# A change to a kernel

A Trainium2 kernel in raw Bass. Each change is traced through the code before it is run; then its result is given, and at the end why.

## The inputs

From the reference program:

~~~python
D_MODEL = 1024
BATCH = 1
SEQ = 256
DEPTH = 2
GRID_W = 64
CTX_LEN = 256
N_MIXERS = 2
N_SUB = 3
D_FF = 2816
MACARON_W = 0.5
NORM_EPS = 1e-6
GDN_DK = 128
GDN_DV = 128
GDN_HEADS = D_MODEL // GDN_DV
GDN_CONV = 5
GDN_CHUNK = 64
GDN_IN = 4 * D_MODEL + 4 * GDN_HEADS
DIFF_HD = 64
DIFF_VD = 2 * DIFF_HD
DIFF_HEADS = D_MODEL // DIFF_VD
DIFF_IN = 3 * D_MODEL
Q_BLOCK = 128
ROPE_BASE = 10000.0
N_GDN = (DEPTH + 1) // 2
N_DIFF = DEPTH // 2
kernel_name = 'hybrid_gdn_diffattn_macaron_dit'
F32 = jnp.float32
_drawn_inputs = setup_inputs
def setup_inputs(seed: int = 0) -> dict:
    key = jax.random.key(seed)
    ks = jax.random.split(key, 24)
    nrm = jax.random.normal
    D = D_MODEL
    dt = jnp.exp(jax.random.uniform(ks[12], (N_GDN, 2, GDN_HEADS), F32, math.log(1e-3), math.log(1e-1)))
    return {
        'x': nrm(ks[0], (BATCH, SEQ, D), F32),
        'c': nrm(ks[1], (BATCH, D), F32),
        'ctx': nrm(ks[2], (BATCH, CTX_LEN, D), F32),
        'c_ctx': nrm(ks[3], (D,), F32),
        'w_mod': nrm(ks[4], (DEPTH, D, N_SUB * 3 * D), F32) * (0.5 * D ** -0.5),
        'b_mod': nrm(ks[5], (DEPTH, N_SUB * 3 * D), F32) * 0.02,
        'norm_pre': 1.0 + 0.02 * nrm(ks[6], (DEPTH, N_SUB, D), F32),
        'norm_post': 1.0 + 0.02 * nrm(ks[7], (DEPTH, N_SUB, D), F32),
        'ffn_w_in': nrm(ks[8], (DEPTH, 2, D, 2 * D_FF), F32) * D ** -0.5,
        'ffn_w_out': nrm(ks[9], (DEPTH, 2, D_FF, D), F32) * D_FF ** -0.5,
        'gdn_w_in': nrm(ks[10], (N_GDN, D, GDN_IN), F32) * D ** -0.5,
        'gdn_conv': nrm(ks[11], (N_GDN, GDN_CONV, 3 * D), F32) * GDN_CONV ** -0.5,
        'gdn_A_log': jnp.log(jax.random.uniform(ks[13], (N_GDN, 2, GDN_HEADS), F32, 1.0, 16.0)),
        'gdn_dt_bias': dt + jnp.log(-jnp.expm1(-dt)),
        'gdn_o_gain': 1.0 + 0.02 * nrm(ks[14], (N_GDN, GDN_DV), F32),
        'gdn_w_out': nrm(ks[15], (N_GDN, D, D), F32) * D ** -0.5,
        'diff_w_in': nrm(ks[16], (N_DIFF, D, DIFF_IN), F32) * D ** -0.5,
        'diff_lambda': nrm(ks[17], (N_DIFF, 4, DIFF_HD), F32) * 0.1,
        'diff_subln': 1.0 + 0.02 * nrm(ks[18], (N_DIFF, DIFF_VD), F32),
        'diff_w_out': nrm(ks[19], (N_DIFF, D, D), F32) * D ** -0.5,
    }
def setup_inputs(seed=0):
    import zlib
    import numpy as np
    out = dict(_drawn_inputs(seed))
    spreads = {}
    factors = {'norm_pre': 4.066,
     'norm_post': 5.508,
     'gdn_o_gain': 8.0,
     'diff_lambda': 5.719,
     'diff_subln': 8.0}
    for name, (base, spread) in spreads.items():
        noise = np.random.default_rng([zlib.crc32(name.encode()), seed]).standard_normal(out[name].shape)
        drawn = base * np.exp(spread * noise) if base else spread * noise
        out[name] = __import__('jax').numpy.asarray(drawn.astype(out[name].dtype))
    for name, factor in factors.items():
        out[name] = (out[name] * factor).astype(out[name].dtype)
    return out
~~~

## The kernel

This version passes the check below. Parts that the changes do not touch are left out, as marked.

~~~python
import math
from contextlib import ExitStack, contextmanager
import numpy as np
import concourse.bass as bass
from concourse import mybir
F32 = mybir.dt.float32
ALU = mybir.AluOpType
ACT = mybir.ActivationFunctionType
AX_X = mybir.AxisListType.X
ds = bass.ds
P = 128
D = 1024
KC = D // P
LAT = 256
CTX = 256
TOK = CTX + LAT
DFF = 2816
FC = DFF // P
# ... lines 19 to 21 left out
TAPS = 5
# ... lines 23 to 25 left out
NC = TOK // P
# ... lines 27 to 35 left out
MSLOTS = 4
MVEC = DEPTH * NSUB * 3
ROWS = {"norms": 96, "conv": 3 * KC * TAPS, "b_mod0": 72, "b_mod1": 72, "cond": 18}
# ... lines 39 to 41 left out
FAST = [0, 2, 3]
AHEAD = 4
N_SUMS = 7
MOD_FIRST = 2
# ... lines 46 to 48 left out
def post_event(n, v):
    return 2 * n + (1 - v) if n < 4 else n + 4
def pre_event(n, v):
    return 2 * n + (1 - v) if n < 5 else 10
# ... lines 53 to 81 left out
    at, places = 0, {}
# ... lines 83 to 86 left out
class Steps:
# ... lines 88 to 96 left out
    def loop(self, count, stride):
        with self.eng.Fori(0, count) as i:
            before = self.n
            self.i, self.stride = i, stride
            yield i
# ... lines 102 to 108 stand in the diff
 prod1_done prod2_done prod3_done prod4_done prod5_done prod6_done prod7_done
 p1_copied u2_copied u4_copied gate1_done gate2_done
 c11_added c21_added c22_added act1_done act2_done sums_made w_sums_made
 out_squared ssq_added post_sum post_rooted post_recip post_root y_scaled
 x_squared x_summed pre_sum pre_rooted pre_recip pre_root h_scaled h_ready
# ... lines 114 to 118 left out
 below_done row_packed rows_ready rows_spread blocks_done base_done
 first_turned first_copied p1_done p1_masked y_done y_updated t_turned t_copied
 v_turned v_scaled k_turned k_copied v_fixed
 ks_done r_done w_done vs_done vo_done s_done s_updated o_done o_scaled o_turned
# ... lines 123 to 129 stand in the diff
                    diff_w_in, diff_lambda, diff_subln, diff_w_out, consts, out):
    places, n_const = constant_places()
    unit0, group0 = [], []
    u = g = 0
# ... lines 134 to 139 left out
    with ExitStack() as ctx:
        def sb(name, shape):
            return ctx.enter_context(nc.sbuf_tensor(name, shape, F32))
        S = {name: ctx.enter_context(nc.semaphore(name)) for name in SEMAPHORES}
        w_landed = [ctx.enter_context(nc.semaphore(f"w_landed{i}")) for i in range(SLOTS)]
        m_landed = [ctx.enter_context(nc.semaphore(f"m_landed{i}")) for i in range(MSLOTS)]
        bank = ctx.enter_context(nc.psum_tensor("bank", [P, 8, 512], F32))
        cst = sb("cst", [P, n_const])
        xs = sb("xs", [P, KC, TOK])
        hs = sb("hs", [P, KC, TOK])
# ... lines 150 to 158 left out
        rt = sb("rt", [P, 8])
        lamv = sb("lamv", [P, 8])
# ... lines 161 to 180 left out
        ident, ones = k_("ident"), k_("ones")
        flat_big = big[:, :, :].rearrange("p a b -> p (a b)")
# ... lines 183 to 271 left out
        ch = [slice(t * P, (t + 1) * P) for t in range(NC)]
        n_lev = len(LEVELS)
        rows_of = [slice(0, HALF), slice(HALF, P)]
        def half_of(t, i):
            return slice(t * P + i * HALF, t * P + (i + 1) * HALF)
        def packed_half(t):
            return slice(t * HALF, (t + 1) * HALF)
        def rounds(one_round):
            def head(i):
                return i if 0 <= i < HEADS else None
            for i in range(1, HEADS + 3):
                one_round(head(i), head(i - 1), head(i - 2), head(i - 3))
        def in_blocks(a):
# ... lines 285 to 291 stand in the diff
        conv_col = prm[:, names.index("conv"), :]
        cond_col = prm[:, names.index("cond"), :]
        side = [slice(CTX, TOK), slice(0, CTX)]
        block = ctx.enter_context(nc.Block())
# ... lines 296 to 301 left out
        a11, a12 = even(hs[:, :, 0:CTX]), odd(hs[:, :, 0:CTX])
        a21, a22 = even(hs[:, :, CTX:TOK]), odd(hs[:, :, CTX:TOK])
# ... lines 304 to 308 left out
        def _(sp):
            sp.dma_start(cst[:, 0:2 * P], consts[:, 0:2 * P]).then_inc(S["consts_landed"], 16)
# ... lines 311 to 317 left out
                (rows_in[8:16, 4, :], c_ctx.rearrange("(c p) -> c p", p=P)),
                (rows_in[16:17, 4, :], gdn_o_gain),
                (rows_in[17:18, 4, :], diff_subln),
            ]
# ... lines 322 to 334 stand in the diff
                             ).then_inc(w_landed[s % SLOTS], 16)
            for n, (kind, l, j) in enumerate(SUBS):
                u = unit0[n]
                if kind == "ffn":
                    w_in, w_out = ffn_w_in[l, j // 2], ffn_w_out[l, j // 2]
                    with sp.Fori(0, FC // 4) as it:
# ... lines 341 to 346 left out
                    with sp.Fori(0, KC // 4) as it:
                        for r in range(4):
                            load(w_out, uo + it * 4 + r, uo + r, FC, P, it * 512 + r * P)
                    if n == 0:
                        sp.wait_ge(S["act2_done"], FC)
                        sp.dma_start(cst[:, 2 * P:], consts[:, 2 * P:]).then_inc(S["consts_landed"], 16)
# ... lines 353 to 355 left out
                else:
                    w_in, w_out = (gdn_w_in[0], gdn_w_out[0]) if kind == "gdn" else (diff_w_in[0], diff_w_out[0])
                    parts = [0, D, 2 * D, 3 * D] if kind == "gdn" else [D, 0, 2 * D]
                    uo = u
                    for i, at in enumerate(parts):
                        for r in range(4):
                            load(w_in, uo, uo, KC, 256, at + r * 256)
                            uo += 1
                        if kind == "gdn" and i == 0:
                            load(w_in, uo, uo, KC, 4 * HEADS, 4 * D)
# ... lines 366 to 374 stand in the diff
                with pool.Fori(0, 9) as v:
                    for k in range(KC):
                        pool.wait_ge(S["mod_taken"], l * 9 * KC + v * KC + k + 1)
                        pool.dma_start(mring[:, k % MSLOTS, :], w_mod[l, k * P:(k + 1) * P, ds(v * D, D)]
                                       ).then_inc(m_landed[k % MSLOTS], 16)
# ... lines 380 to 416 left out
            pool.wait_ge(S["consts_landed"], 32)
# ... lines 418 to 422 left out
            def k_fix(n, par):
                nc.gpsimd.tensor_copy(kall[par][:, 0:CTX].unsqueeze(1), big[:, ds(n + KC, 1), 0:CTX]).then_inc(S["k_fixed"], 1)
# ... lines 425 to 444 left out
        def _(pe):
            mm = nc.tensor.matmul
            turn = nc.tensor.transpose
            pe.wait_ge(S["consts_landed"], 16)
# ... lines 449 to 462 stand in the diff
                    pe.wait_ge(S["m_rows_copied"], i + 1)
                for q in range(4):
                    last = mm(bank[32 * q:32 * q + 2, 4, 0:256], cond[:, k, :],
                              mring[:, k % MSLOTS, q * 256:(q + 1) * 256], start=(k == 0), stop=(k == KC - 1))
                last.then_inc(S["mod_taken"], 1)
            def mod_turn(i):
                pe.wait_ge(S["m_rows_copied"], i + 2)
                turn(bank[:, 5, 0:P], mrow[:, 0:P], ident)
                turn(bank[:, 5, P:2 * P], mrow[:, P:2 * P], ident).then_inc(S["m_turned"], 1)
# ... lines 472 to 474 left out
            def group(g, r, w, rhs, cols=TOK, rows=P, starts=False, ready=None):
                pe.wait_ge(S["acc_freed"], g + 1)
                n_k = w.shape[1]
                for k in range(n_k):
# ... lines 479 to 481 left out
                    if k == 0 and starts:
                        last.then_inc(S["unit_started"], 1)
                last.then_inc(S["acc_done"], 1)
            def post_sum(e):
                pe.wait_ge(S["out_squared"], e * KC + KC)
                pe.wait_ge(S["ssq_added"], (e + 1) * (KC - 1))
                pe.wait_ge(S["x_updated"], KC + 4 * e)
                at = (e % 2) * LAT if e < 8 else LAT
                for t in range(2):
                    last = mm(bank[:, 6, t:t + 1], ssq[:, at + t * P:at + (t + 1) * P], ones[:, 0:1], start=True, stop=True)
                last.then_inc(S["post_sum"], 1)
            def pre_sum(p):
                pe.wait_ge(S["x_summed"], (p + 1) * 3)
                pe.wait_ge(S["h_scaled"], p * 4)
                for t in range(2):
                    for a in range(2):
                        last = mm(bank[:, 7, t:t + 1], ssx[:, a, t * P:(t + 1) * P], ones[:, 0:1], start=(a == 0), stop=(a == 1))
                last.then_inc(S["pre_sum"], 1)
            def post_spread(e):
                pe.wait_ge(S["post_recip"], e + 1)
                for t in range(2):
                    last = mm(bank[:, 6, LAT + t * P:LAT + (t + 1) * P], rt[:, 2 + t:3 + t].to_broadcast([P, P]), ident,
                              start=True, stop=True)
                last.then_inc(S["post_root"], 1)
            def pre_spread(p):
                pe.wait_ge(S["pre_recip"], p + 1)
                for t in range(2):
                    last = mm(bank[:, 7, LAT + t * P:LAT + (t + 1) * P], rt[:, 6 + t:7 + t].to_broadcast([P, P]), ident,
                              start=True, stop=True)
# ... lines 511 to 524 stand in the diff
                    for k in range(4):
                        mod_unit(i, 4 * half + k)
                def first_four():
                    e = post_event(n - 1, 0)
                    p = pre_event(n, 0)
                    def half(q, cols, v):
                        g = g0 + q
                        w = slot(u0 + q // 2, KC, 256)[:, :, (q % 2) * P:(q % 2 + 1) * P]
                        for k in range(KC):
                            if q == 0:
                                pe.wait_ge(S["h_ready"], pre_event(n, v) * KC + k + 1)
                            last = mm(bank[:, g % 4, cols], w[:, k, :], hs[:, k, cols], start=(k == 0), stop=(k == KC - 1),
                                      skip_group_check=True)
                            if k == 0 and (v, q) in ((1, 0), (0, 2)):
                                last.then_inc(S["unit_started"], 1)
# ... lines 540 to 544 left out
                    for q in range(4):
                        if q % 2 == 0:
                            unit_wait(u0 + q // 2, u0 + q // 2)
                        pe.wait_ge(S["acc_freed"], g0 + q + 1)
# ... lines 549 to 552 left out
                    for q in range(4):
                        half(q, side[0], 0).then_inc(S["acc_done"], 1)
                if n in FAST:
# ... lines 556 to 567 left out
                    def ahead_p1(j):
                        if j % 2 == 0:
                            unit_wait(u0 + j, u0 + j)
                        pe.wait_ge(S["acc_freed"], g0 + j + 1)
                        b11 = weights(u0 + j // 2 * 2)[0]
                        product(j, b11, j % 2, a11, True, first="unit_started" if j == 0 else None,
                                need=(lambda k: pe.wait_ge(S["h_ready"], pre_event(n, 1) * KC + 2 * k + 1)) if j == 0 else None
                                ).then_inc(S["prod1_done"], 1)
                    def ahead_p2(j, between=None):
                        pe.wait_ge(S["p1_copied"], before + j + 1)
                        if j == 0:
                            pe.wait_ge(S["h_ready"], (pre_event(n, 1) + 1) * KC)
# ... lines 580 to 618 left out
                    def last_two(j, c, freed):
# ... lines 620 to 625 left out
                        product(z, t4w[c // 2], jj, a22, False, first="unit_started" if freed else None).then_inc(S["prod4_done"], 1)
# ... lines 627 to 666 left out
                    uo, go = u0 + FC, g0
                    def out_group(at, q, v, cols):
                        g = go + at * KC + q
                        r = at * 4 + q
                        if at:
                            starts, unit = q > 0, uo + r
                        else:
                            starts, unit = q < 5, uo + q
                        unit_wait(unit, unit)
                        pe.wait_ge(S["acc_freed"], g + 1)
                        if at == 0 and q == 0:
                            pe.wait_ge(S["act1_done"], before + FC - 1)
                        if at == 0 and q == 3:
                            pe.wait_ge(S["c21_added"], before + FC)
                        if at == 1 and q == 0:
                            pe.wait_ge(S["act2_done"], before + FC)
                        w = slot(unit, FC, P)
                        for k in range(FC):
                            if at == 0 and q == 0 and k == FC - 1:
                                pe.wait_ge(S["act1_done"], before + FC)
                            last = mm(bank[:, g % 4, 0:LAT], w[:, k, :], big[:, k, cols], start=(k == 0), stop=(k == FC - 1))
                            if k == 0 and starts:
                                last.then_inc(S["unit_started"], 1)
                        last.then_inc(S["acc_done"], 1)
                if n == 5:
                    cols = slice(0, LAT)
                    def pair(i, a, fresh=False):
                        for v in range(2):
                            s = u0 + a + v
                            unit_wait(u0 + i * 2 + v, s)
                            for jj in range(2):
                                pe.wait_ge(S["acc_freed"], g0 + i * 4 + (4 if jj else 2))
                                w = slot(s, KC, 256)
                                for k in range(KC):
                                    if fresh and v == 0 and jj == 0:
                                        pe.wait_ge(S["h_ready"], pre_event(n, 0) * KC + k + 1)
                                    last = mm(bank[:, (g0 + 2 * v + jj) % 4, cols], w[:, k, jj * P:(jj + 1) * P],
                                              hs[:, k, side[0]], start=(k == 0), stop=(k == KC - 1))
                                    if k == 0 and jj == 0:
                                        last.then_inc(S["unit_started"], 1)
# ... lines 707 to 713 left out
                    uo, go = u0 + FC, g0 + 2 * FC
                    def out_group(at, q, v, cols):
                        g = go + q
                        unit = uo + q
                        unit_wait(unit, unit)
                        pe.wait_ge(S["acc_freed"], g + 1)
                        w = slot(unit, FC, P)
                        for k in range(FC):
                            if q == 0 and k >= FC - 2:
                                pe.wait_ge(S["acc_freed"], go + 2 * (k - (FC - 2)) + 2)
                            last = mm(bank[:, g % 4, 0:LAT], w[:, k, :], big[:, k, cols], start=(k == 0), stop=(k == FC - 1))
                            if k == 0:
                                last.then_inc(S["unit_started"], 1)
                        last.then_inc(S["acc_done"], 1)
                if kind != "ffn":
                    first_four()
                if kind == "gdn":
# ... lines 731 to 745 left out
                    pe.wait_ge(S["consts_landed"], 32)
                    for i in range(2):
                        for q in range(KC):
                            in_group(ua + 1 + 4 * i + q // 2, q % 2, ga + 1 + KC * i + q)
                            square_sums(KC * i + q)
                            if i == 0 and q == 1:
                                pe.wait_ge(S["acc_freed"], ga + 1 + 4)
# ... lines 753 to 763 left out
                    def late_gate(i, half):
                        unit, g = uz + i // 2, gz + i
                        if half == 0:
                            if i % 2 == 0:
                                unit_wait(unit, unit)
                            pe.wait_ge(S["acc_freed"], g + (2 if i < 6 else 3))
                        w = slot(unit, KC, 256)[:, :, (i % 2) * P:(i % 2 + 1) * P]
                        for k in range(4 * half, 4 * half + 4):
                            last = mm(bank[:, 2 + i % 2, :], w[:, k, :], hs[:, k, :], start=(k == 0), stop=(k == KC - 1),
                                      skip_group_check=True)
                            if k == 0 and i % 2 == 0:
                                last.then_inc(S["unit_started"], 1)
# ... lines 776 to 801 left out
                    def first_turns(g):
                        for d in range(2):
# ... lines 804 to 806 left out
                            src = yy[g % 2][:, 0, :] if d == 0 else tt_[:, 1, :]
# ... lines 808 to 860 left out
                    def new_values(h, st):
                        for d in range(2):
# ... lines 863 to 865 left out
                            elif d == 0:
                                if h == 0:
                                    pe.wait_ge(S["acc_freed"], gz + KC - 1 + 5)
# ... lines 869 to 938 left out
                    pe.wait_ge(S["acc_freed"], gz + 3 + 5)
                    rounds(delta_round)
                    pe.wait_ge(S["head_closed"], HEADS + 1)
                    uo, go = u0 + 17, g0 + 33
                    def out_group(at, q, v, cols):
                        r = q // 2
                        unit_wait(uo + r, uo + r)
                        group(go + at * KC + q, go + q, slot(uo + r, KC, 256)[:, :, (q % 2) * P:(q % 2 + 1) * P],
                              lambda k: big[:, 2 * KC + k, cols], cols=LAT,
                              starts=(q == 0) if at == 0 else (q % 2 == 0 and q > 0))
                if kind == "diff":
# ... lines 950 to 960 left out
                    for r in range(4):
                        ux = u0 + 8 + r
                        unit_wait(ux, ux)
                        for t in range(NC):
                            g = g0 + 16 + 4 * r + t
                            pe.wait_ge(S["acc_freed"], g + 1)
                            for k in range(KC):
                                last = mm(bank[:, g % 4, 0:256], hs[:, k, t * P:(t + 1) * P], slot(ux, KC, 256)[:, k, :],
                                          start=(k == 0), stop=(k == KC - 1))
                                if k == 0 and t == 0:
                                    last.then_inc(S["unit_started"], 1)
# ... lines 972 to 1008 left out
                    uo, go = u0 + 12, g0 + 32
                    def out_group(at, q, v, cols):
                        r = q // 2
                        unit_wait(uo + r, uo + r)
                        group(go + q, go + q, slot(uo + r, KC, 256)[:, :, (q % 2) * P:(q % 2 + 1) * P],
                              lambda k: big[:, 3 * KC + k, 0:LAT], cols=LAT, starts=(q % 2 == 0))
                if n < 4:
                    e, p = post_event(n, 1), pre_event(n + 1, 1)
                    chain = {0: lambda: post_sum(e), 1: lambda: post_spread(e), 4: lambda: pre_sum(p), 5: lambda: pre_spread(p)}
                    for q in range(KC):
                        out_group(0, q, 1, side[1])
# ... lines 1020 to 1041 stand in the diff
            steps = Steps(act, S["act_steps"])
            def inv_root(dst, src, eps, scale):
                steps.link(fn(dst, src, ACT.Ln, bias=eps, scale=scale))
                return fn(dst, dst, ACT.Exp, scale=-0.5)
            act.wait_ge(S["params_ready"], len(ROWS))
            fn(cond[:, :, :].rearrange("p k v -> p v k"),
               cond_col[:, 0:16].rearrange("p (v k) -> p v k", v=2), ACT.Silu).then_inc(S["cond_ready"], 1)
            def post_rooted(e):
                act.wait_ge(S["post_sum"], e + 1)
# ... lines 1051 to 1057 stand in the diff
                       ).then_inc(S["x_squared"], 1)
            def pre_rooted(p):
                act.wait_ge(S["pre_sum"], p + 1)
                fn(rt[:, 4:6], bank[:, 7, 0:2], ACT.Sqrt, bias=eps_col[:, 0:1], scale=1.0 / D).then_inc(S["pre_rooted"], 1)
            def affine(n, v, ks):
                p, m = pre_event(n, v), SUBS[n][1] * 9 + SUBS[n][2] * 3
                act.wait_ge(S["m_ready"], m + 2)
                act.wait_ge(S["scales_ready"], 2 * n + 1)
                for k in ks:
                    act.wait_ge(S["h_scaled"], p * 4 + k // 2 + 1)
                    fn(hs[:, k, side[v]], hs[:, k, side[v]], ACT.Identity, bias=modv[:, m, v, k:k + 1],
                       scale=pre_scale[:, n, v, k:k + 1]).then_inc(S["h_ready"], 1)
            def copy_p1(n, j):
                act.wait_ge(S["prod1_done"], FAST.index(n) * FC + j + 1)
                fn(p1c[j], bank[:, (group0[n] + j) % 4, 0:LAT], ACT.Copy).then_inc(S["p1_copied"], 1)
# ... lines 1073 to 1079 left out
            for n, (kind, l, j) in enumerate(SUBS):
                g0 = group0[n]
                if n in FAST:
# ... lines 1083 to 1086 left out
                    def copy_u4(j, c):
                        act.wait_ge(S["prod5_done"], before + j + 1)
                        fn(u4c[c % 2], x_bank(c), ACT.Copy).then_inc(S["u4_copied"], 1)
# ... lines 1090 to 1092 left out
                    def pair(j, c, short=False):
                        if not short or c:
                            copy_u4(j - 1, c + 3)
                        if not short:
                            act.wait_ge(S["prod1_done"], before + j + 1)
                            fn(p1c[c], x_bank(c), ACT.Copy).then_inc(S["p1_copied"], 1)
# ... lines 1099 to 1106 left out
                        fn(u2c[c % 2], x_bank(c), ACT.Copy).then_inc(S["u2_copied"], 1)
# ... lines 1108 to 1123 left out
                    go = g0
                if n == 5:
                    width, jj0 = LAT, 0
                    def gates(i, r):
                        for jj in range(2):
                            act.wait_ge(S["acc_done"], g0 + i * 4 + jj + 1)
                            act.wait_ge(S["acc_freed"], g0 + i * 4 + 2 * jj + 2)
# ... lines 1131 to 1134 left out
                    go = g0 + 2 * FC
                if kind == "gdn":
                    def conv_chunk(i, q):
                        g = g0 + i * KC + q + (1 if i else 0)
                        act.wait_ge(S["acc_done"], g + 1)
                        fn(conv_in[:, q % 2, :, PAD:PAD + LAT], bank[:, g % 4, :].rearrange("p (s t) -> p s t", s=2),
                           ACT.Copy).then_inc(S["acc_freed"], 1)
# ... lines 1142 to 1148 left out
                    fn(ab[0:32, :], bank[0:32, g % 4, :], ACT.Copy).then_inc(S["acc_freed"], 1)
# ... lines 1150 to 1170 left out
                    def gate_exp(i):
                        g = gz + i
                        act.wait_ge(S["acc_done"], g + 1)
                        if i > 1:
                            act.wait_ge(S["acc_freed"], g + 3)
# ... lines 1176 to 1180 left out
                    def first_copies(g):
                        of("first_turned", g, 2, 1)
                        fn(tt_[:, 0, :], bank[:, 0, :], ACT.Copy).then_inc(S["first_copied"], 1)
                        of("first_turned", g, 2, 2)
                        fn(yy[g % 2][:, 1, :], bank[:, 1, :], ACT.Copy).then_inc(S["first_copied"], 1)
# ... lines 1186 to 1193 left out
                    def copy_t(g, q):
                        for d in range(2):
                            of("t_turned", g, 2 * (n_lev - 1), 2 * q + d + 1)
                            fn(tt_[:, d, :], bank[:, d, :], ACT.Copy).then_inc(S["t_copied"], 1)
                    def copy_k(g):
                        of("k_turned", g, 1, 1)
                        fn(ktok[g % 2], bank[:, 7, :], ACT.Copy).then_inc(S["k_copied"], 1)
# ... lines 1201 to 1256 left out
                    go = g0 + 33
                if kind == "diff":
                    for q in range(KC):
                        g = g0 + q
                        act.wait_ge(S["acc_done"], g + 1)
                        fn(big[:, KC + q, :], bank[:, g % 4, :], ACT.Copy).then_inc(S["acc_freed"], 1)
                    for q in range(KC):
                        g = g0 + KC + q
                        act.wait_ge(S["acc_done"], g + 1)
                        fn(big[:, q, 0:LAT], bank[:, g % 4, 0:LAT], ACT.Copy).then_inc(S["acc_freed"], 1)
                    for r in range(4):
                        for t in range(NC):
                            g = g0 + 16 + 4 * r + t
                            act.wait_ge(S["acc_done"], g + 1)
                            fn(v_rows[:, t, r * 256:(r + 1) * 256], bank[:, g % 4, 0:256], ACT.Copy).then_inc(S["acc_freed"], 1)
                    nc.scalar.preload_act_table_set("natural_log_exp_and_others")
                    act.wait_ge(S["lam_exp"], 1)
                    fn(lamv[:, 2:4], lamv[:, 0:2], ACT.Exp).then_inc(S["lam_exp"], 1)
# ... lines 1275 to 1281 left out
                    def one_head(h, par, more):
                        for t in range(2):
                            of("a_turned", h, 2, t + 1)
                            fn(at_[:, :, t * P:(t + 1) * P], bank[:, 2 + t, :].rearrange("p (k q) -> p k q", k=NC),
                               ACT.Copy).then_inc(S["a_copied"], 1)
# ... lines 1287 to 1300 left out
                    go = g0 + 32
                def evacuate(at, q, v):
# ... lines 1303 to 1309 left out
                    fn(hs[:, chunk, side[v]], bank[:, g % 4, 0:LAT], ACT.Copy, scale=post_scale[:, n, v, chunk:chunk + 1]
                       ).then_inc(S["acc_freed"], 1)
# ... lines 1312 to 1327 left out
                post_rooted(post_event(n, 0))
                if n < 5:
                    p = pre_event(n + 1, 0)
# ... lines 1331 to 1337 left out
                        x_squares(p, 0, (2, 3))
                        pre_rooted(p)
                        nc.scalar.preload_act_table(ACT.Silu)
                    else:
# ... lines 1342 to 1351 stand in the diff
            steps = Steps(dve, S["dve_steps"])
            v_.memset(eps_col[:, 0:1], EPS).then_inc(S["unit_started"], SLOTS - 1)
            v_.memset(eps_col[:, 1:2], EPS * P).then_inc(S["mod_taken"], MSLOTS)
            steps.did(v_.memset(eps_col[:, 2:3], 1.0))
# ... lines 1356 to 1367 stand in the diff
            def mod_columns(i, l):
                dve.wait_ge(S["m_turned"], i + 1)
                turned = bank[:, 5, 0:256].rearrange("p (t q v) -> p v q t", t=2, q=4)[:, 0:2]
                bias = b_mod_col[l][:, ds((i - l * 9) * KC, KC)].rearrange("p (q t) -> p q t", t=2)
                for v in range(2):
                    last = v_.tensor_tensor(modv[:, ds(i, 1), v, :].rearrange("p o (q t) -> p (o q) t", t=2),
                                            turned[:, v], bias, ALU.add)
                last.then_inc(S["m_ready"], 1)
            def scales_pre(n):
# ... lines 1377 to 1379 left out
                v_.scalar_tensor_tensor(pre_scale[:, n], modv[:, m + 1], 1.0,
                                        norms_col[:, at:at + KC].unsqueeze(1).to_broadcast([P, 2, KC]), ALU.add, ALU.mult
# ... lines 1382 to 1389 left out
            def post_recip(e):
                dve.wait_ge(S["post_rooted"], e + 1)
                v_.reciprocal(rt[:, 2:4], rt[:, 0:2]).then_inc(S["post_recip"], 1)
            def update(e, v):
                dve.wait_ge(S["post_root"], e + 1)
                r = bank[:, 6, LAT:TOK].unsqueeze(1).to_broadcast([P, 2, LAT])
                for jx in range(5):
# ... lines 1397 to 1399 left out
                    if jx:
                        y = hs[:, 2 * jx - 2:2 * jx, side[v]]
                        x_ = xs[:, 2 * jx - 2:2 * jx, side[v]]
                        dve.wait_ge(S["y_scaled"], e * 4 + jx)
                        v_.tensor_tensor(x_, x_, y, ALU.add).then_inc(S["x_updated"], 1)
            def x_sums(p, js):
                for jx in js:
                    dve.wait_ge(S["x_squared"], p * 4 + jx + 1)
                    if jx > 1:
                        dve.wait_ge(S["x_summed"], p * 3 + jx - 1)
                    v_.tensor_tensor(ssx, ssx, xsq[jx % 2], ALU.add).then_inc(S["x_summed"], 1)
            def pre_recip(p):
                dve.wait_ge(S["pre_rooted"], p + 1)
                v_.reciprocal(rt[:, 6:8], rt[:, 4:6]).then_inc(S["pre_recip"], 1)
            def h_scale(p, v):
                dve.wait_ge(S["pre_root"], p + 1)
                r = bank[:, 7, LAT:TOK].unsqueeze(1).to_broadcast([P, 2, LAT])
                for jx in range(4):
                    v_.tensor_tensor(hs[:, 2 * jx:2 * jx + 2, side[v]], xs[:, 2 * jx:2 * jx + 2, side[v]], r, ALU.mult
                                     ).then_inc(S["h_scaled"], 1)
# ... lines 1420 to 1437 left out
            def rows_sums(n):
                done, made = (pre_event(n, 0)) * KC, FAST.index(n) * N_SUMS
                for part, ks in enumerate((slice(0, 2), slice(2, 4))):
                    dve.wait_ge(S["h_ready"], done + 4 * part + 4)
                    v_.tensor_tensor(s1[:, ks], a21[:, ks], a22[:, ks], ALU.add).then_inc(S["sums_made"], 1)
# ... lines 1443 to 1446 left out
                    else:
                        dve.wait_ge(S["sums_made"], made + 4)
                        v_.tensor_tensor(s2[:, ks], s1[:, ks], a11[:, ks], ALU.subtract).then_inc(S["sums_made"], 1)
# ... lines 1450 to 1463 stand in the diff
                if n in FAST:
                    fast = FAST.index(n)
                    before, u0 = fast * FC, unit0[n]
# ... lines 1467 to 1471 left out
                    def add_c22(j, c):
                        dve.wait_ge(S["u4_copied"], before + j + 1)
                        dve.wait_ge(S["prod7_done"], before + j + 1)
                        v_.tensor_tensor(u4c[c % 2], u4c[c % 2], bank[:, (g0 + 3) % 4, 0:LAT], ALU.add).then_inc(S["c22_added"], 1)
# ... lines 1476 to 1480 left out
                    def add_c21(j, c):
                        dve.wait_ge(S["prod4_done"], before + j + 1)
                        v_.tensor_tensor(u2c[c % 2], u2c[c % 2], bank[:, (g0 + 3) % 4, 0:LAT], ALU.add).then_inc(S["c21_added"], 1)
# ... lines 1484 to 1488 left out
                    def pair(j, c, short=False, sums=True, mod=None, mod_layer=0):
# ... lines 1490 to 1503 left out
                        if not short:
                            dve.wait_ge(S["p1_copied"], before + j + 1)
                            dve.wait_ge(S["prod2_done"], before + j + 1)
                            v_.tensor_tensor(c11[c], p1c[c], bank[:, (g0 + 2) % 4, 0:LAT], ALU.add).then_inc(S["c11_added"], 1)
# ... lines 1508 to 1531 left out
                    go = g0
                if n == 5:
                    def products(i):
                        for jj in range(2):
                            dve.wait_ge(S["acc_done"], g0 + i * 4 + jj + 3)
                            dve.wait_ge(S["silu_done"], i * 2 + jj + 1)
                            v_.tensor_tensor(big[:, ds(i * 2 + jj, 1), 0:LAT], bank[:, (g0 + 2 + jj) % 4, 0:LAT].unsqueeze(1),
                                             sg[:, jj, 0:LAT].unsqueeze(1), ALU.mult).then_inc(S["acc_freed"], 2)
                    with dve.Fori(0, FC // 2) as i:
                        products(i)
                    go = g0 + 2 * FC
                if kind == "gdn":
                    dve.wait_ge(S["consts_landed"], 32)
                    v_.memset(convp, 0.0).then_inc(S["pads_zeroed"], 1)
                    def conv_chunk(i, q):
                        dve.wait_ge(S["acc_freed"], g0 + 4 + i * KC + q + (2 if i else 1))
# ... lines 1548 to 1563 left out
                    for q in range(KC):
                        conv_chunk(1, q)
                        if q == 1:
                            dve.wait_ge(S["ab_turned"], 1)
                            dve.wait_ge(S["lam_landed"], 48)
# ... lines 1569 to 1591 left out
                    v_.memset(lamv[:, 7:8], 0.0).then_inc(S["sums_copied"], 1)
# ... lines 1593 to 1643 left out
                    def place_base(n, h):
                        for d in range(2):
                            if d == 0 and h is not None:
                                of("w_done", h, 2 * NC, 2 * NC - 1)
                            dst = yy[n % 2][:, 0, :] if d == 0 else tt_[:, 1, :]
# ... lines 1649 to 1671 left out
                    def rest(h, st):
                        for d in range(2):
                            t = WALK[d][st]
                            of("ks_done", h, 6, 2 * (st - 1) + d + 1)
                            v_.scalar_tensor_tensor(r0[:, d, :], bank[:, 2 + d, 0:P], col(F_NEG, d, t, h),
                                                    big[:, h + 2 * KC, ch[t]], ALU.mult, ALU.add).then_inc(S["r_done"], 1)
# ... lines 1678 to 1688 left out
                    def gate_scale(i):
                        of("gate_exp", i, 1, 1)
                        v_.scalar_tensor_tensor(big[:, 3 * KC + i, :], bank[:, (2 + i % 2) if i > 3 else (gz + i) % 4, :],
                                                cond_col[:, 16:17], gate_e[i % 2], ALU.mult, ALU.mult).then_inc(S["acc_freed"], 1)
# ... lines 1693 to 1739 left out
                    go = g0 + 33
                if kind == "diff":
                    lp = lam_row[:, :].rearrange("p (a b c) -> p a b c", a=2, b=2)
                    steps.link(v_.tensor_tensor(lam_prod[:, :, :], lp[:, :, 0, :], lp[:, :, 1, :], ALU.mult))
                    v_.tensor_reduce(lamv[:, 0:2], lam_prod[:, :, :], axis=AX_X, op=ALU.add).then_inc(S["lam_exp"], 1)
# ... lines 1745 to 1751 left out
                    def rotary(n, par):
# ... lines 1753 to 1758 left out
                        v_.tensor_tensor(qrot, rtmp[:, 0, :], rtmp2[:, 0, :], ALU.add).then_inc(S["rotated"], 1)
                        v_.tensor_tensor(kall[par][:, CTX:TOK], rtmp[:, 1, :], rtmp2[:, 1, :], ALU.add).then_inc(S["rotated"], 1)
# ... lines 1761 to 1766 left out
                    def one_head(h, par, more):
# ... lines 1768 to 1770 left out
                        for t in range(2):
# ... lines 1772 to 1775 left out
                            v_.scalar_tensor_tensor(amix[:, t, :], pr[:, 2 * t + 1, :], st[:, 16 + t:17 + t], amix[:, t, :],
                                                    ALU.mult, ALU.add).then_inc(S["mixed_done"], 1)
# ... lines 1778 to 1786 left out
                    go = g0 + 32
                if kind != "ffn":
                    dve.wait_ge(S["head_closed"], HEADS + 1 if kind == "gdn" else 2 * HEADS + 2)
                def add_square(q, v):
                    e = post_event(n, v)
                    dve.wait_ge(S["out_squared"], e * KC + q + 1)
                    if q > 1:
                        dve.wait_ge(S["ssq_added"], e * (KC - 1) + q - 1)
                    v_.tensor_tensor(ssq[:, side[v]], ssq[:, side[v]], sq[:, q % 2, side[v]], ALU.add
                                     ).then_inc(S["ssq_added"], 1)
# ... lines 1797 to 1799 left out
                if n < 4:
                    e, p = post_event(n, 1), pre_event(n + 1, 1)
                    chain = {1: lambda: update(e, 1), 2: lambda: x_sums(p, (1,)), 3: lambda: x_sums(p, (2, 3)),
                             4: lambda: pre_recip(p), 5: lambda: h_scale(p, 1)}
                    for q in range(1, KC):
                        add_square(q, 1)
                    post_recip(e)
                    for q in range(1, KC):
# ... lines 1808 to 1816 stand in the diff
                        weight_sum(FAST.index(n + 1), 0, 0, t)
                post_recip(e)
                between(0)
                update(e, 0)
                if n < 5:
                    p = pre_event(n + 1, 0)
                    x_sums(p, (1, 2, 3))
                    between(1)
                    pre_recip(p)
                    between(2)
                    h_scale(p, 0)
# ... lines 1828 to 1849 left out
~~~

## The check

Each version is built for the chip and then run in the instruction-level simulator with its race detector on. The run must end, and the outputs must be finite and agree with the reference within bounds. A version can fail by a data race, a semaphore race, a deadlock, NaN or inf, wrong values, a read of memory that it has not written, or a refusal by the build. The simulator fills memory that was never written with NaN and refuses most reads of bytes that still belong to an earlier tile.

## Change 1, to the kernel above

~~~diff
--- before.py
+++ after.py
@@ -102,7 +102,7 @@
             assert self.n - before == stride, (self.n - before, stride)
         self.i, self.n = None, before + count * stride
 SEMAPHORES = """
- consts_landed rows_landed x_landed lam_landed unit_started mod_taken
+ consts_landed rows_landed ctx_landed x_landed lam_landed unit_started mod_taken
  rows_turned params_ready x_turned x_updated cond_ready banks_set pads_zeroed
  m_rows_copied m_turned m_ready
  acc_done acc_freed silu_done scales_ready
@@ -123,7 +123,7 @@
  lam_exp
  k_fixed turned_back rotated scores_done max_done probs_done mixed_done a_turned a_copied
  attn_done attn_squared attn_sum attn_root
- y_turned y_copied out_landed
+ xy_turned xy_copied y_out_ready out_landed
 """.split()
 def hybrid_backbone(nc, x, c, ctx_in, c_ctx, w_mod, b_mod, norm_pre, norm_post, ffn_w_in, ffn_w_out,
                     gdn_w_in, gdn_conv, gdn_A_log, gdn_dt_bias, gdn_o_gain, gdn_w_out,
@@ -285,7 +285,8 @@
             return a.rearrange("p (t k i) -> p t k i", t=NC, k=P // BASE)
         rows_in = flat_big[:, 0:len(ROWS) * P].rearrange("p (a b) -> p a b", a=len(ROWS))
         x_in = flat_big[:, 1024:1024 + NC * D].rearrange("p (t d) -> p t d", t=NC)
-        y_out = flat_big[:, 0:2 * D].rearrange("p (t d) -> p t d", t=2)
+        x_rows = flat_big[:, FC * TOK:FC * TOK + 2 * D].rearrange("p (t d) -> p t d", t=2)
+        y_rows = flat_big[:, FC * TOK + 2 * D:FC * TOK + 4 * D].rearrange("p (t d) -> p t d", t=2)
         names = list(ROWS)
         b_mod_col = [prm[:, names.index(f"b_mod{l}"), :] for l in range(DEPTH)]
         norms_col = prm[:, names.index("norms"), :]
@@ -322,13 +323,14 @@
             assert len(small) == N_SMALL
             for dst, src in small:
                 sp.dma_start(dst, src).then_inc(S["rows_landed"], 16)
-            sp.dma_start(x_in[:, 0:2, :], ctx_in[0].rearrange("(t p) d -> p t d", p=P)).then_inc(S["x_landed"], 16)
+            sp.dma_start(x_in[:, 0:2, :], ctx_in[0].rearrange("(t p) d -> p t d", p=P)).then_inc(S["ctx_landed"], 16)
             sp.dma_start(x_in[:, 2:4, :], x[0].rearrange("(t p) d -> p t d", p=P)).then_inc(S["x_landed"], 16)
             for dst, src in ((alog[:, :], gdn_A_log), (dtb[:, :], gdn_dt_bias)):
                 sp.dma_start(dst, src.rearrange("o d h -> o (d h)").to_broadcast([P, 2 * HEADS])
                              ).then_inc(S["lam_landed"], 16)
             sp.dma_start(lam_row[:, :], diff_lambda.rearrange("o a b -> o (a b)").to_broadcast([P, 4 * HALF])
                          ).then_inc(S["lam_landed"], 16)
+            sp.wait_ge(S["mod_taken"], MSLOTS + 4)
             def load(w, unit, s, k, width, at, rows=P):
                 sp.wait_ge(S["unit_started"], unit + 1)
                 sp.dma_start(slot(s, k, width), w[:, ds(at, width)].rearrange("(k p) n -> p k n", p=rows)
@@ -366,9 +368,10 @@
                             uo += 1
                     for r in range(4):
                         load(w_out, uo + r, uo + r, KC, 256, r * 256)
-            sp.wait_ge(S["y_copied"], KC)
-            sp.dma_start(out[0].rearrange("(t p) d -> p t d", p=P), y_out).then_inc(S["out_landed"], 16)
-            sp.wait_ge(S["out_landed"], 16)
+            for t in range(2):
+                sp.wait_ge(S["y_out_ready"], t + 1)
+                sp.dma_start(out[0, t * P:(t + 1) * P, :], x_rows[:, t, :]).then_inc(S["out_landed"], 16)
+            sp.wait_ge(S["out_landed"], 32)
         @block.gpsimd
         def _(pool):
             def mod_loads(l):
@@ -449,14 +452,6 @@
             pe.wait_ge(S["rows_landed"], N_SMALL * 16)
             for b, rows in enumerate(ROWS.values()):
                 turn(bank[:, b, 0:rows], rows_in[0:rows, b, :], ident[0:rows, 0:rows]).then_inc(S["rows_turned"], 1)
-            pe.wait_ge(S["x_landed"], 32)
-            for k in range(KC):
-                b = (5 + k) % 8
-                if k >= 3:
-                    pe.wait_ge(S["params_ready"], k - 2)
-                for t in range(NC):
-                    last = turn(bank[:, b, t * P:(t + 1) * P], x_in[:, t, k * P:(k + 1) * P], ident)
-                last.then_inc(S["x_turned"], 1)
             def mod_unit(i, k):
                 pe.wait_ge(m_landed[k % MSLOTS], i * (KC * 16 // MSLOTS) + (k // MSLOTS + 1) * 16)
                 if k == 0:
@@ -511,14 +506,31 @@
                 last.then_inc(S["pre_root"], 1)
             def nothing():
                 pass
+            def turn_x(v, jx):
+                b = (6, 7, 0, 1, 2, 3, 6, 7)[4 * (1 - v) + jx]
+                if jx == 0:
+                    pe.wait_ge(S["ctx_landed" if v else "x_landed"], 16)
+                if v == 0 and jx > 1:
+                    pe.wait_ge(S["x_updated"], jx - 1)
+                for a in range(2):
+                    for t in range(2):
+                        last = turn(bank[:, b, a * LAT + t * P:a * LAT + (t + 1) * P],
+                                    x_in[:, 2 * (1 - v) + t, (2 * jx + a) * P:(2 * jx + a + 1) * P], ident)
+                last.then_inc(S["x_turned"], 1)
             pe.wait_ge(S["cond_ready"], 1)
-            pe.wait_ge(S["x_updated"], KC)
-            between_mods = {1: lambda: pre_sum(0), 2: lambda: pre_spread(0), 5: lambda: pre_sum(1), 6: lambda: pre_spread(1)}
-            for i in range(MOD_FIRST):
-                for k in range(KC):
-                    mod_unit(i, k)
-                    between_mods.get(i * KC + k, nothing)()
-                mod_turn(i)
+            for k in range(MSLOTS):
+                mod_unit(0, k)
+            for v in (1, 0):
+                for jx in range(4):
+                    turn_x(v, jx)
+                    if jx % 2:
+                        mod_unit(0, MSLOTS + 2 * (1 - v) + jx // 2)
+            between_mods = {0: lambda: pre_sum(0), 2: lambda: pre_spread(0), 4: lambda: mod_turn(0), 5: lambda: pre_sum(1),
+                            6: lambda: pre_spread(1)}
+            for k in range(KC):
+                mod_unit(1, k)
+                between_mods.get(k, nothing)()
+            mod_turn(1)
             for n, (kind, l, j) in enumerate(SUBS):
                 u0, g0 = unit0[n], group0[n]
                 def mod_four(i, half):
@@ -1020,22 +1032,33 @@
                     for q in range(KC):
                         out_group(1, q, 0, side[0])
                         chain.get(q, nothing)()
-                else:
+                elif n == 4:
                     for q in range(KC):
-                        out_group(0, q, 0, slice(0, LAT) if n > 4 else side[0])
+                        out_group(0, q, 0, side[0])
                     e = post_event(n, 0)
                     post_sum(e)
                     post_spread(e)
-                    if n == 4:
-                        pre_sum(pre_event(5, 0))
-                        pre_spread(pre_event(5, 0))
-            for k in range(KC):
-                pe.wait_ge(S["x_updated"], KC + 4 * 9 + k // 2 + 1)
-                if k >= 4:
-                    pe.wait_ge(S["y_copied"], k - 3)
-                for t in range(2):
-                    last = turn(bank[:, k % 4, t * P:(t + 1) * P], xs[:, k, CTX + t * P:CTX + (t + 1) * P], ident)
-                last.then_inc(S["y_turned"], 1)
+                    pre_sum(pre_event(5, 0))
+                    pre_spread(pre_event(5, 0))
+                else:
+                    def turn_row(src, at, k):
+                        for t in range(2):
+                            last = turn(bank[:, at, t * P:(t + 1) * P],
+                                        src[:, k, CTX + t * P:CTX + (t + 1) * P], ident)
+                        last.then_inc(S["xy_turned"], 1)
+                    pe.wait_ge(S["x_updated"], KC + 4 * 9)
+                    for q in range(KC):
+                        out_group(0, q, 0, slice(0, LAT))
+                        if q:
+                            pe.wait_ge(S["xy_copied"], 2 * q - 1)
+                        turn_row(xs, 4, q)
+                        if q:
+                            pe.wait_ge(S["acc_freed"], go + q + 4)
+                            turn_row(hs, 5, q - 1)
+                    post_sum(post_event(n, 0))
+                    pe.wait_ge(S["acc_freed"], go + KC + 4)
+                    pe.wait_ge(S["xy_copied"], 2 * KC - 1)
+                    turn_row(hs, 5, KC - 1)
         @block.scalar
         def _(act):
             fn = nc.scalar.activation
@@ -1051,7 +1074,7 @@
                 fn(rt[:, 0:2], bank[:, 6, 0:2], ACT.Sqrt, bias=eps_col[:, 0:1], scale=1.0 / D).then_inc(S["post_rooted"], 1)
             def x_squares(p, v, js):
                 for jx in js:
-                    act.wait_ge(S["x_updated"], 2 * jx + 2 if p < 2 else KC + 4 * (p - 2) + jx + 1)
+                    act.wait_ge(S["x_updated"], 4 * p + jx + 1)
                     if jx == 3:
                         act.wait_ge(S["x_summed"], p * 3 + 1)
                     fn(ssx if jx == 0 else xsq[jx % 2], xs[:, 2 * jx:2 * jx + 2, side[v]], ACT.Square
@@ -1342,10 +1365,6 @@
                         x_squares(p, 0, range(4))
                         pre_rooted(p)
                     affine(n + 1, 0, range(KC))
-            for k in range(KC):
-                act.wait_ge(S["y_turned"], k + 1)
-                fn(y_out[:, :, k * P:(k + 1) * P], bank[:, k % 4, 0:2 * P].rearrange("p (t f) -> p t f", t=2),
-                   ACT.Copy).then_inc(S["y_copied"], 1)
         @block.vector
         def _(dve):
             v_ = nc.vector
@@ -1356,12 +1375,14 @@
             for b, rows in enumerate(ROWS.values()):
                 dve.wait_ge(S["rows_turned"], b + 1)
                 v_.tensor_copy(prm[:, b, 0:rows], bank[:, b, 0:rows]).then_inc(S["params_ready"], 1)
-            for k in range(KC):
-                dve.wait_ge(S["x_turned"], k + 1)
-                v_.tensor_copy(xs[:, k, :], bank[:, (5 + k) % 8, :]).then_inc(S["x_updated"], 1)
-            dve.wait_ge(S["x_updated"], KC)
+            dve.wait_ge(S["params_ready"], len(ROWS))
             v_.memset(bank[:, 4, 0:256], 0.0).then_inc(S["m_rows_copied"], 1)
-            v_.memset(lamv[:, 7:8], 0.0).then_inc(S["acc_freed"], 4)
+            def copy_x(v):
+                for jx in range(4):
+                    dve.wait_ge(S["x_turned"], 4 * (1 - v) + jx + 1)
+                    v_.tensor_copy(xs[:, 2 * jx:2 * jx + 2, side[v]],
+                                   bank[:, (6, 7, 0, 1, 2, 3, 6, 7)[4 * (1 - v) + jx], :].rearrange("p (a t) -> p a t", a=2)
+                                   ).then_inc(S["x_updated"], 1)
             def mod_rows(i):
                 dve.wait_ge(S["mod_taken"], i * KC + (MSLOTS + KC))
                 v_.tensor_copy(mrow[:, :], bank[:, 4, 0:256]).then_inc(S["m_rows_copied"], 1)
@@ -1450,14 +1471,22 @@
                         v_.tensor_tensor(s3[:, ks], a11[:, ks], a21[:, ks], ALU.subtract).then_inc(S["sums_made"], 1)
                 dve.wait_ge(S["sums_made"], made + 5)
                 v_.tensor_tensor(s4, a12, s2, ALU.subtract).then_inc(S["sums_made"], 1)
-            for v in (1, 0):
-                p = pre_event(0, v)
-                x_sums(p, (1, 2, 3))
-                pre_recip(p)
-                h_scale(p, v)
-            for i in range(MOD_FIRST):
-                mod_rows(i)
-                mod_columns(i, 0)
+            p = pre_event(0, 1)
+            copy_x(1)
+            x_sums(p, (1, 2, 3))
+            copy_x(0)
+            dve.wait_ge(S["x_updated"], KC)
+            v_.memset(lamv[:, 7:8], 0.0).then_inc(S["acc_freed"], 4)
+            mod_rows(0)
+            pre_recip(p)
+            h_scale(p, 1)
+            p = pre_event(0, 0)
+            x_sums(p, (1, 2, 3))
+            mod_columns(0, 0)
+            pre_recip(p)
+            h_scale(p, 0)
+            mod_rows(1)
+            mod_columns(1, 0)
             scales_pre(0)
             for n, (kind, l, j) in enumerate(SUBS):
                 g0 = group0[n]
@@ -1808,9 +1837,30 @@
                         add_square(q, 0)
                         if q in chain:
                             chain[q]()
-                else:
+                elif n == 4:
                     for q in range(1, KC):
                         add_square(q, 0)
+                else:
+                    def copy_row(dst, at, k, done):
+                        dve.wait_ge(S["xy_turned"], done)
+                        v_.tensor_copy(dst[:, :, k * P:(k + 1) * P],
+                                       bank[:, at, 0:LAT].rearrange("p (t f) -> p t f", t=2)
+                                       ).then_inc(S["xy_copied"], 1)
+                    for q in range(KC):
+                        if q:
+                            add_square(q, 0)
+                        copy_row(x_rows, 4, q, 2 * q if q else 1)
+                        if q:
+                            copy_row(y_rows, 5, q - 1, 2 * q + 1)
+                    e = post_event(n, 0)
+                    copy_row(y_rows, 5, KC - 1, 2 * KC)
+                    post_recip(e)
+                    dve.wait_ge(S["post_recip"], e + 1)
+                    dve.wait_ge(S["xy_copied"], 2 * KC)
+                    for t in range(2):
+                        v_.scalar_tensor_tensor(x_rows[:, t, :], y_rows[:, t, :], rt[:, 2 + t:3 + t], x_rows[:, t, :],
+                                                ALU.mult, ALU.add).then_inc(S["y_out_ready"], 1)
+                    continue
                 e = post_event(n, 0)
                 def between(t):
                     if n + 1 in FAST:
~~~

### Trace

1. Hunks in order.
 - Semaphores: `ctx_landed`, `xy_turned`, `xy_copied`, `y_out_ready` added; `y_turned`, `y_copied` gone.
 - `y_out` replaced by `x_rows`, `y_rows` in `flat_big` from `FC*TOK`.
 - SP: context rows signal `ctx_landed`; weight loads gated on `mod_taken`; the output leaves in two DMAs.
 - PE start: transposes of x move after the first mod units, in banks 6,7,0,1,2,3,6,7; sums and spreads interleave with mod units.
 - PE end: n=5 transposes xs and hs into banks 4 and 5; no `post_spread`.
 - ACT: `x_squares` threshold; final copies removed.
 - DVE: `copy_x`, reordered prologue, `copy_row`, final multiply-add, `continue`.

2. Space. `x_rows` spans elements 11264 to 13312 and `y_rows` 13312 to 15360. The gdn code writes `big[:, 3 * KC + i, :]` with i up to 7, so `big` holds at least 32*512 = 16384 elements. In bounds. The n=5 products write chunks 0 to 21 only, ending at 11264.

3. Does the SP gate `mod_taken >= MSLOTS + 4` hang? DVE's memset gives 4, and PE units (0,0) to (0,3) give 8. Those units need `m_landed` (pool DMAs, whose thresholds k+1 = 1..4 are met at once), `cond_ready` and `m_rows_copied >= 1`. `cond_ready` needs rows, and the SP issues the row loads before the gate. `m_rows_copied` 1 comes from the bank 4 memset, which now waits only for `params_ready` 5. No weight is needed, so no cycle.

4. Is the earlier memset of bank 4 safe? The old wait covered x transposes in bank 4. The new list omits banks 4 and 5. The row transpose into bank 4 has been copied before `params_ready` reaches 5, and PE writes bank 4 again only after `m_rows_copied`.

5. `turn_x`. For v=1, jx=0..3 the banks are 6,7,0,1; for v=0 they are 2,3,6,7. Banks 0 to 3 held parameter rows; PE waited on `cond_ready`, which ACT raises after `params_ready` 5, so those reads are over. Reuse of bank 6 waits `x_updated >= 1` and of bank 7 `x_updated >= 2`, exactly the copies of context jx=0 and 1. The indices agree: `x_in[:, 2*(1-v)+t]` is 0,1 for context, and `copy_x` writes `side[1]`, which is 0:CTX. `x_landed` now totals 16 and the printed wait asks 16.

6. Can `pre_sum(0)` write bank 7 while DVE still reads it in `copy_x(0)`, jx=3? `pre_sum(0)` waits only `x_summed >= 3`, which DVE reaches before `copy_x(0)`, so that wait does not protect it. However `mod_unit(1, 0)` precedes it on PE and waits `m_rows_copied >= 2`. That comes from `mod_rows(0)`, placed after `copy_x(0)` and after `dve.wait_ge(S["x_updated"], KC)`. The order holds. The Trainium skill makes any two engines on one bank and quadrant at the same time a collision, so PE's wait in `mod_unit(1, 0)` is needed.

7. Prologue waits, run through.
 - `mod_rows(0)` needs `mod_taken` 12: 4 + 8 units, where units 4,5,6,7 come from `MSLOTS + 2*(1-v) + jx//2`.
 - After (1,0), `pre_sum(0)`; ACT roots; DVE `pre_recip(0)`; after (1,2) `pre_spread(0)`; DVE `h_scale` gives `h_scaled` 4.
 - DVE `x_sums(1)` needs ACT squares at `x_updated` 5..8, already present.
 - After (1,4) `mod_turn(0)` needs `m_rows_copied` 2; DVE `mod_columns(0)` follows.
 - After (1,5) `pre_sum(1)` needs `x_summed` 6 and `h_scaled` 4.
 - After (1,6) `pre_spread(1)` needs `pre_recip` 2, behind `mod_columns(0)`, whose `m_turned` 1 is already sent.
 - `mod_rows(1)` needs 20 = 4 + 16, then `mod_turn(1)` needs 3.
 Every wait is fed from earlier entries. `mrow` is rewritten only after `m_turned` 1, since `mod_columns(0)` waits for it.

8. `ssx` reuse: ACT's first square of event 1 overwrites what `pre_sum(0)` reads. The ACT prologue lines are left out and unchanged; `pre_rooted(0)` before event 1's squares is the printed scheme of events. Thresholds `4*p + jx + 1`: p=0 gives 1..4, p=1 gives 5..8, and p=10 gives 41, equal to the old 8 + 32 + 1.

9. `acc_freed` gets its initial 4 after `x_updated` 8, so banks 0 to 3 are drained of x copies before any product starts.

10. End of n=5: counts. PE sends xs0 = 1, then for q: xs_q = 2q, hs_(q-1) = 2q+1, and hs7 = 16. DVE waits 1; 2q and 2q+1; 16. Trip q=1: 2 and 3. Trip q=4: 8 and 9. Last: 14, 15, then 16. PE before xs_q waits `xy_copied >= 2q-1`; for q=2 that is 3, meaning x0, x1, y0 are out of banks 4 and 5. The final hs7 waits 15, so y6 has left bank 5.

11. Does PE read hs too early? Evacuation of group go+q-1 brings `acc_freed` to 4+go+q, exactly the wait `go + q + 4`; the last wait is go+8+4 for chunk 7. xs is complete at `x_updated` 8 + 36 = 44, which PE waits for first.

12. Could banks 4 and 5 still be in use by modulation work? PE's own mod_turn waits on `m_rows_copied`, so bank 4 has been read. Bank 5's first write follows `xy_copied >= 1`, which DVE raises after its earlier column reads. DVE is strict FIFO by the Trainium skill.

13. Is there a cycle at the end? DVE's `add_square(q)` needs ACT's square of group q, which PE produced before turning xs_q. `post_sum` needs `ssq_added` 70, reached after `add_square(7)`, before DVE's copy of x7. DVE's last y copy precedes `post_recip`, while PE's hs7 transpose needs no root. ACT's `post_rooted` follows `post_sum`. No cycle.

14. Final arithmetic. `rt[:, 2 + t]` holds 1/root for token t*128+p on partition p, matching the transposed rows. hs carries `post_scale`, as in `update`. The multiply-add waits `post_recip` 10 and `xy_copied` 16, and both SBUF operands start at partition 0. In-place operands coincide exactly. Each half raises `y_out_ready`; SP waits t+1 and then 32 on `out_landed`. The `continue` drops only the update and its `post_root` use, whose PE producer is also dropped.

15. Weighing: no fault found. The riskiest new access is `pre_sum(0)` into bank 7 against `copy_x(0)`; `pe.wait_ge(S["m_rows_copied"], i + 1)` in `mod_unit(1, 0)` closes it. The left-out ACT prologue is the remaining uncertainty. The forecast is a pass.

Verdict before the run: it passes the check (chance of passing: 88 in 100).

### Result

The version passed the check. It also gave the right result on a Trainium2 chip.

## Why change 1 passed

A near version failed with a data race:

~~~text
PsumBankConflict: PSUM bank conflict (core 0): PE WRITE(bank) and the earlier DVE READ(bank) both use PSUM bank 4, partitions 0-31, and nothing orders them: the earlier instruction is DVE instruction #1584 and engine PE is only synchronized with DVE instructions through #1583.
Prior Instruction I-12786 : DVE TensorCopy wait:S[xy_turned]>=1 out=[dt.float32@big_set+11264:[[16384, 128], [1024, 2], [1, 128]]] in=[dt.float32@bank_set+2048:[[4096, 128], [1, 256]]]  update:S[xy_copied]++1
[cut]
~~~

From that version to this one:

~~~diff
--- before.py
+++ after.py
@@ -1044,5 +1044,5 @@
                     def turn_row(src, at, k):
                         for t in range(2):
-                            last = turn(bank[:, 4 + k % 2, at + t * P:at + (t + 1) * P],
+                            last = turn(bank[:, at, t * P:(t + 1) * P],
                                         src[:, k, CTX + t * P:CTX + (t + 1) * P], ident)
                         last.then_inc(S["xy_turned"], 1)
@@ -1050,13 +1050,14 @@
                     for q in range(KC):
                         out_group(0, q, 0, slice(0, LAT))
-                        if q > 1:
-                            pe.wait_ge(S["xy_copied"], 2 * (q - 1))
-                        turn_row(xs, 0, q)
+                        if q:
+                            pe.wait_ge(S["xy_copied"], 2 * q - 1)
+                        turn_row(xs, 4, q)
                         if q:
                             pe.wait_ge(S["acc_freed"], go + q + 4)
-                            turn_row(hs, LAT, q - 1)
+                            turn_row(hs, 5, q - 1)
                     post_sum(post_event(n, 0))
                     pe.wait_ge(S["acc_freed"], go + KC + 4)
-                    turn_row(hs, LAT, KC - 1)
+                    pe.wait_ge(S["xy_copied"], 2 * KC - 1)
+                    turn_row(hs, 5, KC - 1)
         @block.scalar
         def _(act):
@@ -1844,14 +1845,14 @@
                         dve.wait_ge(S["xy_turned"], done)
                         v_.tensor_copy(dst[:, :, k * P:(k + 1) * P],
-                                       bank[:, 4 + k % 2, at:at + LAT].rearrange("p (t f) -> p t f", t=2)
+                                       bank[:, at, 0:LAT].rearrange("p (t f) -> p t f", t=2)
                                        ).then_inc(S["xy_copied"], 1)
                     for q in range(KC):
                         if q:
                             add_square(q, 0)
-                        copy_row(x_rows, 0, q, 2 * q if q else 1)
+                        copy_row(x_rows, 4, q, 2 * q if q else 1)
                         if q:
-                            copy_row(y_rows, LAT, q - 1, 2 * q + 1)
+                            copy_row(y_rows, 5, q - 1, 2 * q + 1)
                     e = post_event(n, 0)
-                    copy_row(y_rows, LAT, KC - 1, 2 * KC)
+                    copy_row(y_rows, 5, KC - 1, 2 * KC)
                     post_recip(e)
                     dve.wait_ge(S["post_recip"], e + 1)
~~~

The easiest place to break is the end of sub-layer 5, where PE turns `xs` and `hs` rows into PSUM while DVE copies earlier rows out.

In this version x rows use only bank 4 and y rows only bank 5. DVE's copies raise `xy_copied` in the order x0, x1, y0, x2, y1, and so on: x_q ends at 2q for q of at least 1, y_(q-1) at 2q+1. Before `turn_row(xs, 4, q)`, `pe.wait_ge(S["xy_copied"], 2 * q - 1)` therefore covers x_(q-1) in bank 4, and for q of 2 or more also y_(q-2) in bank 5. The last `hs` turn waits for 15, which is y6.

The near version used `bank[:, 4 + k % 2, ...]`, with x and y of one row in the two halves of a bank, and waited only when q > 1. At q = 1 the turn of hs row 0 went into bank 4 with no wait on DVE's copy of x row 0. The message names that read: `xy_turned>=1`, out at 11264, in at bank offset 2048 (4 × 512, bank 4). The printed part of the message does not name the PE write, but the code leaves only this hs turn: the next PE write to bank 4, the turn of xs row 2, follows a wait for `xy_copied` 2.

The rule, from the PSUM skill page and the message, is bank by quadrant: disjoint columns do not help.

The trace in hindsight. The forecast was right. Step 10 decided it: its counts at the tail (3 at q = 2, 15 before the last turn) are those that order PE after DVE, and step 11 closed the `hs` read with `go + q + 4`. The same bank rule was applied in step 6 to `pre_sum(0)` and bank 7.

Step 8 on `ssx` rested on left-out ACT lines, and step 13 on ACT squares and roots not fully printed. The race-free simulator run settles these doubts for the checker, and the right result on the chip is one run there.

To carry over. When a change turns rows into PSUM on PE while DVE copies earlier ones out, count for each turn which copy last read that bank, whatever columns it used, and check that PE's wait covers that copy, the first trips included.
